# A change to a kernel

A Trainium2 kernel in Tile. Each change is traced through the code before it is run; then its result is given, and at the end why.

## The inputs

From the reference program:

~~~python
D_MODEL = 1024
BATCH = 1
SEQ = 256
DEPTH = 2
N_MIXERS = 3
BLOCK = 128
EPS = 1e-6
NEG = -1e30
SB_HEADS = 16
SB_HEAD_DIM = 64
DIL_GROUPS = ((128, 1), (512, 4), (2048, 16))
DIL_HEADS = 8
DIL_HEAD_DIM = 64
N_BUCKETS = 32
BUCKET_MAX_DIST = 2048
MLA_HEADS = 16
MLA_Q_RANK = 384
MLA_KV_RANK = 256
MLA_NOPE = 64
MLA_ROPE = 32
MLA_V = 64
ROPE_THETA = 10000.0
D_FF = 2816
CONV_W = 3
GRID_W = 64
CTX_LEN = 256
BRANCH_W = 512
NA_HEADS = 8
NA_DH = BRANCH_W // NA_HEADS
NA_WIN_R = 8
NA_WIN_C = 16
DA_HEADS = 4
DA_DH = 64
DA_VD = 2 * DA_DH
DA_QK = DA_HEADS * 2 * DA_DH
GM_GROUPS = 4
GM_CHUNK = 128
GM_GW = BRANCH_W // GM_GROUPS
N_BRANCH = 3
N_EXPERTS = 16
EC_CAPACITY = 2
EXPERT_FF = 1024
Q_BLOCK = 128
ROPE_AXIS = DA_DH // 2
N_MOD = 6
KV_SIZES = (BRANCH_W, BRANCH_W, DA_QK, DA_HEADS * DA_VD)
Q_SIZES = (BRANCH_W, DA_QK, BRANCH_W, BRANCH_W, N_BRANCH * D_MODEL)
KV_COLS = sum(KV_SIZES)
PROJ_COLS = KV_COLS + sum(Q_SIZES)
_drawn_inputs = setup_inputs
def setup_inputs(seed=0):
    out = dict(first_inputs(seed))
    for name, value in second_inputs(seed + 1).items():
        if name != "x":
            out[name + "_2"] = value
    return out
def setup_inputs(seed=0):
    import zlib
    import numpy as np
    out = dict(_drawn_inputs(seed))
    spreads = {}
    factors = {'b_ada_2': 4.487,
     'g_norm1_2': 6.529,
     'g_norm2_2': 8.0,
     'na_rpb_2': 8.0,
     'da_lam_q1_2': 8.0,
     'da_lam_k1_2': 8.0,
     'da_lam_q2_2': 8.0,
     'da_lam_k2_2': 8.0,
     'da_subln_g_2': 8.0,
     'gm_ln_g_2': 8.0,
     'gm_ln_b_2': 8.0,
     'gm_b_s_2': 7.076}
    for name, (base, spread) in spreads.items():
        noise = np.random.default_rng([zlib.crc32(name.encode()), seed]).standard_normal(out[name].shape)
        drawn = base * np.exp(spread * noise) if base else spread * noise
        out[name] = jnp.asarray(drawn.astype(out[name].dtype))
    for name, factor in factors.items():
        out[name] = (out[name] * factor).astype(out[name].dtype)
    return out
~~~

## The kernel

This version passes the check below. Parts that the changes do not touch are left out, as marked.

~~~python
import math
from contextlib import ExitStack
import numpy as np
import concourse.bass as bass
from concourse import mybir
from concourse._compat import with_exitstack
from concourse.masks import make_identity
F32 = mybir.dt.float32
F32R = mybir.dt.float32r
U32 = mybir.dt.uint32
AF = mybir.ActivationFunctionType
ALU = mybir.AluOpType
# ... lines 13 to 15 left out
D = 1024
# ... lines 17 to 59 left out
def model(ctx, tc, I, out):
    nc = tc.nc
    act, dve, pool_e, pe = nc.scalar, nc.vector, nc.gpsimd, nc.tensor
# ... lines 63 to 69 stand in the diff
        return psum.tile([128, 512], F32, name=name, tag="ps")
    def mm3(o, s, m, start, stop):
        pe.matmul(o, s[0], m[0], start=start, stop=False, skip_group_check=True)
        pe.matmul(o, s[0], m[1], start=False, stop=False, skip_group_check=True)
# ... lines 74 to 82 stand in the diff
        dims[-1] = [-step, n]
        return bass.AP(tensor=a.tensor, offset=a.offset + step * (n - 1), ap=dims)
    class Cat:
        def __init__(self, parts, n=4):
            self.parts, self.n = parts, n
        def __getitem__(self, ix):
            k = ix[1]
            if isinstance(k, slice):
                p, k = k.start // self.n, slice(k.start % self.n, (k.stop - 1) % self.n + 1)
            else:
                p, k = k // self.n, k % self.n
            return self.parts[p][(ix[0], k) + tuple(ix[2:])]
    class Flat:
        def __init__(self, parts, c):
            self.parts, self.c = parts, c
        def __getitem__(self, ix):
            _, k, cs = ix if len(ix) == 3 else (*ix, slice(0, self.c))
            a, b = k * self.c + cs.start, k * self.c + cs.stop
            return self.parts[a // 512][:, a % 512:(b - 1) % 512 + 1]
    class Ring:
        def __init__(self, stack, name, n, nh, order=None):
            if order is None:
                self.ps = [opool(stack, name, bufs=n, reuse_waits="tile")]
            else:
                ps = [opool(stack, f"{name}_{i}", reuse_waits="tile") for i in range(n)]
                self.ps = [ps[i] for i in order]
            self.at = 0
            self.h = opool(stack, name + "h", bufs=4 * nh, reuse_waits="tile") if nh else None
        def load(self, src, k, c):
            w = self.ps[self.at % len(self.ps)].tile([128, 2048], F32, name="w", tag="w8")
            self.at += 1
# ... lines 114 to 124 stand in the diff
            f = v.rearrange("p k c -> p (k c)")
            his, los = [], []
            for i in range(4):
                part = f[:, i * 512:i * 512 + 512]
                hi = p.tile([128, 512], F32R, name="wh", tag="wh")
                act.activation(hi, part, AF.Copy)
                lo = p.tile([128, 512], F32R, name="wl", tag="wl")
                dve.tensor_tensor(lo, part, hi.bitcast(F32), op=ALU.subtract)
                his.append(hi)
                los.append(lo)
# ... lines 135 to 140 stand in the diff
    sth = ExitStack()
    st1 = ExitStack()
    ring = Ring(sth, "rA", 3, 2)
    ring0 = ring.ps[0]
    ring.ps = [ring0, ring0, ring0, opool(st1, "rA3", reuse_waits="tile")]
    np_ = opool(st1, "np", reuse_waits="tile")
    st2 = ExitStack()
    ring.ps += [opool(st2, "rA4", reuse_waits="tile"), opool(st2, "rA5", reuse_waits="tile")]
# ... lines 149 to 151 left out
    ident = per.tile([128, 128], F32, name="ident")
# ... lines 153 to 155 left out
    cols = per.tile([128, 128], F32, name="cols")
    cw = [np_.tile([128, 176], F32, name=f"cw{l}") for l in range(2)]
    scT = per.tile([128, 8, 32], F32, name="scT")
    neglam = [per.tile([128, 1], F32, name=f"nl{l}") for l in range(2)]
    gsub = per.tile([128, 2], F32, name="gsub")
    modT = [per.tile([128, 3, 4, 4, 2], F32, name=f"modT{l}") for l in range(2)]
    gtr = [per.tile([128, 512], F32, name=f"gtr{l}") for l in range(2)]
    Amod = [[[per.tile([128, 8], F32, name=f"A{l}{s}{n}") for n in range(2)] for s in range(2)] for l in range(2)]
    rpbr = dram.tile([1, 7568], F32, name="rpbr")
    fdist = dram.tile([24, 384], F32, name="fdist")
# ... lines 166 to 181 stand in the diff
            pool_e.memset(scT, 0.0)
            act.activation(scT[:, :, 0:2], cols[:, 96:112].rearrange("p (r k) -> p k r", r=2), AF.Silu)
            for l in range(2):
                dve.tensor_scalar(gsub[:, l:l + 1], cols[:, 112 + l:113 + l], 1.0 - LAM_INIT[l], None, op0=ALU.mult)
# ... lines 186 to 237 left out
    def weave(*lists, then=None):
        at = [0] * len(lists)
# ... lines 240 to 242 left out
        for _ in range(sum(len(x) for x in lists)):
# ... lines 244 to 299 left out
    def hl_tile(p, tag, n, w, bufs=1):
# ... lines 301 to 304 left out
            return hl_tile(p[0], "hT", 4, S)
# ... lines 306 to 308 left out
        return tuple(Cat(x) for x in zip(hT_part(p, 0), hT_part(p, 1)))
    def norm_T(sp, x, xn, h, A=None, B=None, g=None, ny=None):
        run(norm_units(sp, x, xn, h, A, B, g, ny))
    def norm_units(sp, x, xn, h, A=None, B=None, g=None, ny=None, alone=False):
        def turned(t, c):
            def f():
                ts = slice(t * 128, t * 128 + 128)
# ... lines 316 to 341 left out
        dve.tensor_tensor(lo, src, hi.bitcast(F32), op=ALU.subtract)
    def u_projT(ring, src, h, evac):
        st = {}
# ... lines 345 to 376 left out
    def u_out(ring, src, kt, lhs, acc, last=2, fine=False):
# ... lines 378 to 382 left out
        def mk(ks, ts, ns=None):
# ... lines 384 to 401 left out
    def bcast_row(p, src, n, tag, bufs=1):
# ... lines 403 to 417 left out
        h = hl_tile(np_, "hT", 8, S)
        norm_T(np_, xr, xn, h, g=gb)
        return h, bcast_row(np_, I["norm_gains"][l, n + 1], D, "gb", 2)
    def u_mod(ring, l, g):
        st = {}
        def first():
            st["b"] = bank("b")
            mt = st["mt"] = per.tile([128, 512], F32, name="mt", tag="mt", bufs=1)
# ... lines 426 to 430 left out
        def part(k0):
            def f():
                if k0 == 0:
                    first()
                for k in range(k0, k0 + 2):
                    w = ring.load(I["w_ada_2"][l][k * 128:(k + 1) * 128, g * 2048:(g + 1) * 2048], 1, 2048)
                    for j in range(4):
                        pe.matmul(st["b"][32 * j:32 * j + 32], scT[:, k], w[:, 0, j * 512:j * 512 + 512], start=k == 0,
                                  stop=k == 7, skip_group_check=True)
            return f
        def fin():
            mt = st["mt"]
# ... lines 443 to 449 stand in the diff
            if g == 2:
                act.activation(gtr[l][64:128], mt[64:128], AF.Copy)
            for (gg, j0, n) in ((0, 2, 0), (2, 0, 1)):
# ... lines 453 to 476 left out
    def ev_copy(dst, scale=1.0):
# ... lines 478 to 481 left out
    def stick_breaking(l):
        with ExitStack() as st:
            h, gb = first_norm(l, 0)
            ap = opool(st, "sb", reuse_waits="tile")
# ... lines 486 to 502 left out
            def zz(p):
                def f():
# ... lines 505 to 509 left out
                    for j in range(2):
                        r = slice(64 * j, 64 * j + 64)
                        pe.matmul(bb[j][:, 256:384], kT[r, p, 128:256], qT[r, p, 128:256], start=True, stop=True,
                                  skip_group_check=True)
# ... lines 514 to 556 left out
            zp = opool(st, "sbz", reuse_waits="tile")
# ... lines 558 to 564 left out
            oT += hl_tile(np_, "hT", 8, S)
# ... lines 566 to 573 left out
    def softmax(sp, src, dst, ndim=2, scaled=True):
        nm = sp.tile([128, 1], F32, name="nm", tag="nm", bufs=6)
        dve.tensor_reduce(nm, src, axis=AX.XY if ndim == 3 else AX.X, op=ALU.max, negate=True)
        sm = sp.tile([128, 1], F32, name="sm", tag="sm", bufs=6)
        act.activation(dst, src, AF.Exp, bias=nm, accum_out=sm)
# ... lines 579 to 583 left out
    def dilated(l):
        with ExitStack() as st:
            h, gb = first_norm(l, 0)
            ap = opool(st, "dl", reuse_waits="tile")
# ... lines 588 to 591 left out
            def qk(pp):
                def tiles():
# ... lines 594 to 606 left out
            def ss(hd):
                pp, p2, j = hd // 4, hd // 2 % 2, hd % 2
                def f():
                    qT, kT, tb = QK[pp]
                    r = slice(64 * j, 64 * j + 64)
                    P = PP[hd] = [ap.tile([128, 3, 128], F32, name="P0", tag="P0", bufs=2),
                                  ap.tile([128, 3, 256], F32, name="P1", tag="P1", bufs=2)]
                    b0, b1, b2 = bank("b"), bank("b"), bank("b")
# ... lines 615 to 626 left out
            def tt(hd):
                def f():
                    P = PP[hd]
# ... lines 630 to 640 left out
            def av(p):
                def f():
                    b = bank("b")
                    for g in range(3):
                        for j in range(2):
# ... lines 646 to 649 left out
                            pe.matmul(o[:, 128:256], v[:, g, 1, hc], pt[:, g, 256:384], start=False, stop=g == 2,
                                      skip_group_check=True)
                    if p == 2:
                        oT.append(hl_tile(np_, "hT", 8, S))
# ... lines 654 to 678 left out
    def conv_ffn(l, mid=None):
        with ExitStack() as st:
            hv_ = opool(st, "hv", bufs=8, reuse_waits="tile")
            hd_ = opool(st, "hd", bufs=4, reuse_waits="tile")
            h, gb = first_norm(l, 2)
            ap = opool(st, "ff", reuse_waits="tile")
# ... lines 685 to 687 left out
            def up(ch):
# ... lines 689 to 692 left out
                for f2 in range(2):
# ... lines 694 to 696 left out
                    for i, w in enumerate((wg, wv)):
                        ps = b[:, i * 256:i * 256 + 256]
                        for k in range(8):
                            mm3(ps, sub(w, slice(None), k, slice(f2 * 128, f2 * 128 + 128)), sub(h, slice(None), k), k == 0, k == 7)
                    for i in range(2):
                        ps = b[:, i * 256:i * 256 + 256]
# ... lines 703 to 744 left out
    ring.ps, ring.at = [ring.ps[i % 6] for i in range(ring.at, ring.at + 6) if i % 6 < 4], 0
    late = opool(ctx, "late", side="right")
    xc = late.tile([128, 2, D], F32, name="xc", tag="w8")
    nc.sync.dma_start(xc, I["ctx_2"].rearrange("b (t p) d -> p (b t) d", p=128))
    iota_f = late.tile([128, 512], F32, name="iota_f")
# ... lines 750 to 757 stand in the diff
    pool_e.iota(tokid, pattern=[[128, 2]], base=0, channel_multiplier=1, allow_small_or_imprecise_dtypes=True)
    ones16 = late.tile([16, 128], F32R, name="ones16")
    dve.tensor_scalar(ones16, ident[:16, :], 0.0, 1.0, op0=ALU.mult, op1=ALU.add)
    sh, sh1 = ExitStack(), ExitStack()
    def hps():
        p = opool(sh1, "hp1", reuse_waits="tile", side="right")
        return opool(sh, "hp", reuse_waits="tile", side="right"), p
    hp = hps()
# ... lines 766 to 772 left out
    ring.ps = [ring0]
    X = (xr, xc)
    RT = {}
    def u_route(l, s, sp, half, pieces):
        st = {"r": {}, "h2": {}, "b": {}}
# ... lines 778 to 791 left out
        def sq(t, i):
            def f():
# ... lines 794 to 804 left out
                if i == n - 1:
                    pool_e.tensor_scalar(ss[t][:, 3:4], ss[t][:, i - 1:i], ss[t][:, i:i + 1], EPS, op0=ALU.add, op1=ALU.add)
                    st["r"][t] = rpow(late, ss[t][:, 3:4])
            return f
        def tr(t, i, on_act):
            def f():
                c = pieces[t][i]
# ... lines 812 to 820 stand in the diff
                    dve.tensor_copy(dst, b)
            return f
        def logits(t, i):
            def f():
# ... lines 825 to 831 stand in the diff
            def f():
                if t == 0:
                    st["aff"] = late.tile([128, 2, 16], F32, name="aff", tag="aff")
                aff = st["aff"][:, t]
                dve.scalar_tensor_tensor(aff, st["b"][t][:, 0:16], st["r"][t], BW, op0=ALU.mult, op1=ALU.add)
                mx = late.tile([128, 1], F32, name="mx", tag="mx", bufs=2)
                dve.tensor_reduce(mx, aff, axis=AX.X, op=ALU.max, negate=True)
                sm = late.tile([128, 1], F32, name="smx", tag="smx", bufs=2)
# ... lines 840 to 870 left out
        st = {}
# ... lines 872 to 881 left out
    def u_pieces(s, r, hp, tmp=None):
        xs = {}
        def at(t, n):
# ... lines 885 to 887 left out
        def hi(t, n):
            def f():
                x, h, _ = at(t, n)
# ... lines 891 to 906 left out
        if tmp is not None:
            return xs, [slow(*i) for i in tn]
        return xs, [hi(*i) for i in tn], [lo(*i) for i in tn]
    def u_gather(l, s, xs, engines):
        banks = {}
        def mm(c):
            def f():
# ... lines 914 to 920 stand in the diff
                to = xs["to"](c)
                bv = banks[c].rearrange("p (g e c) -> p g e c", e=to.shape[2], c=32)
                if engines[c % 2] is act:
                    act.activation(to, bv, AF.Identity, scale=Amod[l][s][1][:, c:c + 1], bias=shiftcol(l, s, 1, c))
                else:
                    dve.tensor_scalar(to, bv, Amod[l][s][1][:, c:c + 1], shiftcol(l, s, 1, c), op0=ALU.mult, op1=ALU.add)
            return f
        return [mm(c) for c in range(8)], [ev(c) for c in range(8)]
    def attn_streams(l, hp, tail, ring0=None):
        win = I["w_in_2"][l]
        with ExitStack() as st0:
            if l == 0:
                W8 = opool(st0, "qk", reuse_waits="tile").tile([128, 2, 4, S], F32R, name="qk")
# ... lines 934 to 942 left out
            ep = opool(st0, "ea", reuse_waits="tile")
            wsT = ep.tile([128, 512 + (64, 1088)[l]], F32, name="wsT")[:, :512]
            ring = ring0 or Ring(st0, f"rB{l}", 3, 2)
            sa = opool(st0, "sa", reuse_waits="tile")
            sb = opool(st0, "sb", reuse_waits="tile")
            ap = opool(st0, "at", reuse_waits="tile")
            NS = 5
            NP = 7
# ... lines 951 to 965 left out
            def g_rope(parts, h):
                out, last = [], None
                for k, col, scale in parts:
                    for i in range(2):
# ... lines 970 to 973 left out
                        def fin(st=st, k=k, i=i):
                            raw = st["raw"]
                            b2 = bank("b")
# ... lines 977 to 983 left out
                        last = fin
# ... lines 985 to 1033 left out
            def scores(b, slot, t, nk):
                w, ts = W8[:, slot], slice(t * 128, t * 128 + 128)
# ... lines 1036 to 1038 left out
            def na_units(isx, qT, ks, vs, y):
# ... lines 1040 to 1069 left out
                def tt(hd):
                    def f():
                        P = PP[hd]
# ... lines 1073 to 1103 left out
            def da_units(qT, ks, vs, y):
                nk = len(ks)
                w_ = 256 * nk
                PP, OB, AT = {}, {}, {}
# ... lines 1108 to 1110 left out
                def ss(u):
                    hd, t = divmod(u, 2)
                    def f():
                        P, R = [], []
# ... lines 1115 to 1128 left out
                def ta(u):
                    hd, t = divmod(u, 2)
                    def f():
# ... lines 1132 to 1136 left out
                        at = AT[u] = ap.tile([128, 512], F32, name="aT", tag="P", bufs=NP)
                        act.activation(at[:, :w_], b[:, :w_], AF.Copy)
                    return f
                def av(u):
                    hd, t = divmod(u, 2)
                    def f():
                        at = AT[u]
                        for kt in range(2 * nk):
                            pe.matmul(OB[t][:, hd * 128:hd * 128 + 128], at[:, kt * 128:kt * 128 + 128],
                                      vs[kt // 2][:, kt % 2, hd * 128:hd * 128 + 128], start=kt == 0, stop=kt == 2 * nk - 1,
                                      skip_group_check=True)
# ... lines 1148 to 1236 left out
            def stream(s, h, start, fill, nxt=None, before_out=None):
                between = []
                isx = s == 0
                if isx:
# ... lines 1241 to 1243 left out
                    ks, vs = [kvc[0], kx], [kvc[1], vx]
                else:
                    g1 = g_k(kvc[0], KA, h) + g_v(kvc[1], VA, h)
                    ks, vs = [kvc[0]], [kvc[1]]
# ... lines 1248 to 1265 left out
                yb = []
# ... lines 1267 to 1348 left out
            if l == 0:
# ... lines 1350 to 1352 left out
                xs = {}
                def ctx_pieces():
# ... lines 1355 to 1357 left out
                    xs["G"] = gp.tile([128, 2, 512], F32R, name="G", tag="G")
# ... lines 1359 to 1367 left out
            else:
                W8 = late.tile([128, 2, 4, S], F32R, name="qk", tag="w8")
# ... lines 1370 to 1373 left out
                return stream(0, hx, [], u_mod(ring, 1, 2)), None
    def moe(l, ss, hp, sh, r, tail, ctx=None):
        ns = len(ss)
# ... lines 1377 to 1391 stand in the diff
            rg = mo.tile([128, 32], F32, name="rg")
            def rowsel(sel, p0):
                sv = sel.rearrange("p (r s c) -> p r s c", r=rep, s=ns)
                for s in range(ns):
                    dve.tensor_copy(sv[:, :, s], ident[:, p0 + s:p0 + s + 1, None].to_broadcast([128, rep, 32]))
            rst = ExitStack()
            rp = opool(rst, "rt", reuse_waits="tile", side="right")
            sel16 = rp.tile([16, 2 * ns, rep, ns, 32], F32, name="sel16")
            pool_e.memset(sel16, 0.0)
            def sel(s):
                si = ss.index(s)
                val, ixf = RT[s]
                dve.tensor_scalar(sel16[:, si, :, si], ixf[:, None, :].to_broadcast([16, rep, 32]), float(256 * si), None,
# ... lines 1405 to 1433 stand in the diff
            hb0 = [bank("h") for _ in range(4 if ns == 2 else 1)]
            if ns == 2:
                ctx["to"] = lambda c: xin[:, :, c, :, 1]
                gc, ec = ctx["gather"]
                run([u for c in range(2, 6) for u in (ec[c - 2], gc[c])])
            run(px[:2])
            if ns == 2:
                run([ec[4], gc[6], ec[5], gc[7], ec[6], ec[7]])
            xs["G"] = (ctx["gp"] if ctx else rp).tile([128, 2, 512], F32R, name="G", tag="G")
            oh = u_onehot(0, lambda: per.tile([128, 512], F32R, name="bd", tag="mt", bufs=1), xs["G"])
            run([oh[0], pl[0], oh[1], pl[1], oh[2]])
# ... lines 1445 to 1459 stand in the diff
            for i in range(2):
                for si in range(ns):
                    pe.matmul(brg[:, 16 * i:16 * i + 16], sel16[:, i * ns + si].rearrange("p r s c -> p (r s c)"),
                              ident[:16, :16], start=si == 0, stop=si == ns - 1, skip_group_check=True)
            if ns == 2:
                for q in range(2):
                    r_ = slice(64 * q, 64 * q + 64)
                    dve.tensor_copy(rg[r_, 0:16].rearrange("p (i g) -> p i g", i=2),
# ... lines 1468 to 1472 left out
            ap = opool(st, "ex", reuse_waits="tile")
            gt = ap.tile([128, D], F32, name="gt")
            def pairs(hb):
                Se, yb, last = {}, {}, {}
                def gated(hb):
                    hd = ap.tile([128, 1024], F32, name="hd", tag="hd")
                    for n in range(2):
                        c = slice(n * 512, n * 512 + 512)
                        act.activation(hd[:, c], hb[n], AF.Silu)
                        dve.tensor_tensor(hd[:, c], hb[2 + n], hd[:, c], op=ALU.mult)
                    return hd
                def turned(p, hd):
                    for n in range(2):
# ... lines 1486 to 1520 stand in the diff
                        dve.tensor_scalar(Se[p], iota_f, rg[:, p:p + 1], None, op0=ALU.is_equal)
                    if i % 2 == 0:
                        yb["g"] = per.tile([128, 512], F32, name="yg", tag="mt", bufs=1)
                    yg = yb["g"]
                    xs_ = slice(i * 256, i * 256 + 256)
                    yh = ap.tile([128, 256], F32R, name="yh", tag="yh", bufs=2)
                    yl = ap.tile([128, 256], F32R, name="yl", tag="yl", bufs=2)
                    dve.scalar_tensor_tensor(yg[:, c_], last[i] if p == 7 else yb[p][n][:, c_], rg[:, 8 + p:9 + p], gt[:, xs_], op0=ALU.mult, op1=ALU.mult)
                    evac_hl(yh, yl, yg[:, c_])
                    for s in reversed(ss):
                        for t in range(2):
# ... lines 1532 to 1534 left out
                            pe.matmul(b[:, :256], lhs, yl, start=False, stop=True)
                            x = X[s][:, t, xs_]
                            dve.tensor_tensor(x, x, b[:, :256], op=ALU.add)
                hd = gated(hb)
# ... lines 1539 to 1545 stand in the diff
                            added(p - 2, i)
                    hd = gated(hb)
                    second(p - 1)
                turned(6, hd)
                added(5, 0)
                added(5, 1)
                added(5, 2)
                added(5, 3)
# ... lines 1554 to 1569 stand in the diff
                for n in range(ns):
                    ns_ = slice(n * 512, n * 512 + 512)
                    act.activation(hd[64:128, ns_], hb[n][0:64], AF.Silu)
                    dve.tensor_tensor(hd[64:128, ns_], hb[n][64:128], hd[64:128, ns_], op=ALU.mult)
                return hd
            def second_product(e, hd):
                w2 = I["w_e2_2"][l, e]
                Se = ap.tile([128, 256 * ns], F32R, name="Se", tag="Se", bufs=1)
                dve.tensor_scalar(Se, iota_f[:, :256 * ns], rg[:, e:e + 1], None, op0=ALU.is_equal)
# ... lines 1579 to 1617 stand in the diff
                        c_ = slice(c, c + 256)
# ... lines 1619 to 1625 stand in the diff
                            for t in range(2):
                                b = bank("b")
                                lhs = Se[:, s * 256 + t * 128:s * 256 + t * 128 + 128]
                                pe.matmul(b[:, :256], lhs, yh, start=True, stop=False)
                                pe.matmul(b[:, :256], lhs, yl, start=False, stop=True)
                                x = X[s][:, t, xs_]
                                dve.tensor_tensor(x, x, b[:, :256], op=ALU.add)
            gate_rows(ap, gt, l, 1, rowsel, (lambda: per.tile([128, 512], F32, name="sel", tag="mt", bufs=1)) if ns == 2 else None)
            if ns == 2:
                return pairs(hb0)
            hd = gated(0, hb0)
# ... lines 1637 to 1646 stand in the diff
    tail = ExitStack()
    r, ctx_g = attn_streams(0, hp, tail, ring)
    sth.close()
    moe(0, [0, 1], hp, sh, r, tail, ctx_g)
    sh1.close()
    hp = hps()
    r, _ = attn_streams(1, hp, tail)
# ... lines 1654 to 1668 left out
def kernel(**inputs):
# ... lines 1670 to 1673 left out
    arrays, I = {}, {}
# ... lines 1675 to 1678 left out
    for key, a in arrays.items():
        I[key[3:-5]] = nc.dram_tensor(key, a.shape, mybir.dt.from_np(a.dtype), kind="ExternalInput").ap()
# ... lines 1681 to 1685 left out
~~~

## The check

Each version is built for the chip and then run in the instruction-level simulator with its race detector on. The run must end, and the outputs must be finite and agree with the reference within bounds. A version can fail by a data race, a semaphore race, a deadlock, NaN or inf, wrong values, a read of memory that it has not written, or a refusal by the build. The simulator fills memory that was never written with NaN and refuses most reads of bytes that still belong to an earlier tile. Tile gives a tile its slot at its first write; tiles of one tag take their slots in the order in which the code first writes them, while other ready work may be reordered; a deadlock over slots is found when the kernel is built.

## Change 1, to the kernel above

~~~diff
--- before.py
+++ after.py
@@ -63,7 +63,7 @@
     def opool(stack, name, bufs=1, **kw):
         return stack.enter_context(tc.tile_pool(name=name, bufs=bufs, **kw))
     per = opool(ctx, "per")
-    early = [opool(ctx, f"early{i}", reuse_waits="tile") for i in range(2)]
+    early = opool(ctx, "early", reuse_waits="tile")
     psum = opool(ctx, "psum", bufs=8, space=PSUM)
     dram = opool(ctx, "dram", space=DRAM)
     def bank(name):
@@ -74,9 +74,9 @@
         pe.matmul(o, s[1], m[0], start=False, stop=stop, skip_group_check=True)
     def sub(hl, *ix):
         return hl[0][ix], hl[1][ix]
-    def pair(k, start=0):
-        o = k // 2 * 256 + k % 2 - start
-        return slice(o, o + 255, 2)
+    def quad(k):
+        o = k // 4 * 512 + k % 4
+        return slice(o, o + 509, 4)
     def backwards(a):
         dims = [list(d) for d in a.ap]
         step, n = dims[-1]
@@ -114,11 +114,6 @@
             v = w[:, :k * c].rearrange("p (k c) -> p k c", c=c)
             nc.sync.dma_start(v, src.rearrange("(k p) c -> p k c", p=128))
             return v
-        def load_pairs(self, src):
-            w = self.ps[self.at % len(self.ps)].tile([128, 2048], F32, name="w", tag="w8")
-            self.at += 1
-            nc.sync.dma_start(w, src.rearrange("(p k) c -> p (k c)", k=2))
-            return w.rearrange("p (k c) -> p k c", k=2)
         def split(self, v, p=None):
             p = p or self.h
             c = v.shape[2]
@@ -135,6 +130,57 @@
             return Flat(his, c), Flat(los, c)
         def hl(self, src, k, c, p=None):
             return self.split(self.load(src, k, c), p)
+    class Blocks:
+        def __init__(self, places, first):
+            self.places = [("whole", p) if len(p) == 1 else ("halves", p) for p in places]
+            self.first, self.at, self.tiles = first, 0, {}
+        def halves(self, i):
+            kind, p = self.places[i]
+            if i not in self.tiles:
+                if kind == "whole":
+                    t = p[0].tile([128, 4096], F32, name="w", tag="w16")
+                    self.tiles[i] = [t[:, 0:2048], t[:, 2048:4096], t]
+                else:
+                    self.tiles[i] = [q.tile([128, 2048], F32, name="w", tag="w8") for q in p]
+            return self.tiles[i]
+        def start(self, srcs):
+            assert len(srcs) == self.first and self.at == 0
+            out = [self.halves(i)[:2] for i in range(self.first)]
+            self.at = self.first
+            for j in range(2):
+                for d, src in zip(out, srcs):
+                    nc.sync.dma_start(d[j].rearrange("p (k c) -> p k c", k=2),
+                                      src.rearrange("(p k) c -> p k c", k=4)[:, 2 * j:2 * j + 2])
+            return [self.block(d) for d in out]
+        def block(self, d):
+            return Cat([x.rearrange("p (k c) -> p k c", c=1024) for x in d], 2 if len(d) == 2 else 4)
+        def take(self):
+            n, at, f = len(self.places), self.at, self.first
+            self.at += 1
+            if n <= at < n + f:
+                free = [self.halves(i)[j] for j in range(2) for i in range(f)]
+                return free[2 * (at - n):2 * (at - n) + 2]
+            h = self.halves(at % n)
+            return h[2:] if len(h) == 3 else h
+        def load(self, src):
+            d = self.take()
+            v = src.rearrange("(p k) c -> p k c", k=4)
+            if len(d) == 1:
+                nc.sync.dma_start(d[0], src.rearrange("(p k) c -> p (k c)", k=4))
+            else:
+                for j in range(2):
+                    nc.sync.dma_start(d[j].rearrange("p (k c) -> p k c", k=2), v[:, 2 * j:2 * j + 2])
+            return self.block(d)
+        def load_columns(self, srcs):
+            out, d = [], []
+            for src in srcs:
+                if not d:
+                    t = self.take()
+                    d = [x[:, i:i + 1024] for x in t for i in range(0, x.shape[1], 1024)]
+                w = d.pop(0).rearrange("p (k c) -> p k c", k=4)
+                nc.sync.dma_start(w, src.rearrange("(p k) c -> p k c", k=4))
+                out.append(w)
+            return out
     xr = per.tile([128, 2, D], F32, name="xr")
     for t in range(2):
         nc.sync.dma_start(xr[:, t], I["x"][0, t * 128:t * 128 + 128])
@@ -166,16 +212,16 @@
     b = bank("b")
     nc.sync.dma_start(rows[64:80], I["g_norm1_2"].rearrange("l (c p) -> (l c) p", p=128))
     nc.sync.dma_start(rows[80:96], I["g_norm2_2"].rearrange("l (c p) -> (l c) p", p=128))
-    rows2 = per.tile([128, 512], F32, name="rows2", tag="mt", bufs=1)[0:8, 0:256]
-    nc.sync.dma_start(rows2, I["g_norm2_2"].rearrange("l (i q) -> (l i) q", q=256))
+    rows2 = per.tile([128, 512], F32, name="rows2", tag="mt", bufs=1)[0:4]
+    nc.sync.dma_start(rows2, I["g_norm2_2"].rearrange("l (i q) -> (l i) q", q=512))
     nc.sync.dma_start(rows[96:104], I["c_2"].rearrange("b (c p) -> (b c) p", p=128))
     nc.sync.dma_start(rows[104:112], I["c_ctx_2"].rearrange("(c p) -> c p", p=128))
     nc.sync.dma_start(rows[112:114], I["da_subln_g_2"])
     pe.transpose(b[:, :128], rows, ident)
-    for k in range(2):
-        pe.transpose(b[:, 128 + 8 * k:136 + 8 * k], rows2[:, pair(k)], ident[:8, :8])
+    for k in range(4):
+        pe.transpose(b[:, 128 + 4 * k:132 + 4 * k], rows2[:, quad(k)], ident[:4, :4])
     dve.tensor_copy(cols, b[:, :128])
-    dve.tensor_copy(cols[:, 80:96].rearrange("p (i k) -> p k i", k=2), b[:, 128:144].rearrange("p (k i) -> p k i", k=2))
+    dve.tensor_copy(cols[:, 80:96].rearrange("p (i k) -> p k i", k=4), b[:, 128:144].rearrange("p (k i) -> p k i", k=4))
     def prologue():
         with ExitStack() as st:
             tp = opool(st, "pro", side="right")
@@ -443,7 +489,7 @@
             dve.tensor_tensor(mt, mt, st["b"], op=ALU.add)
             b2 = bank("b")
             for q in range(4):
-                pe.transpose(b2[:, q * 128:q * 128 + 128], mt[:, pair(q) if g else slice(q * 128, q * 128 + 128)], ident)
+                pe.transpose(b2[:, q * 128:q * 128 + 128], mt[:, quad(q) if g else slice(q * 128, q * 128 + 128)], ident)
             dve.tensor_copy(modT[l][:, g], b2.rearrange("p (b j r) -> p b j r", b=4, j=4)[:, :, :, 0:2])
             if g == 1:
                 act.activation(gtr[l][0:64], mt[0:64], AF.Copy)
@@ -750,8 +796,8 @@
     pool_e.iota(iota_f, pattern=[[1, 512]], base=0, channel_multiplier=0, allow_small_or_imprecise_dtypes=True)
     WR = [late.tile([128, 8, 16], F32, name=f"wr{l}") for l in range(2)]
     for l in range(2):
-        nc.sync.dma_start(WR[l].rearrange("p (i k) e -> p i k e", k=2),
-                          I["w_router_2"][l].rearrange("(i p k) e -> p i k e", p=128, k=2))
+        nc.sync.dma_start(WR[l].rearrange("p (i k) e -> p i k e", k=4),
+                          I["w_router_2"][l].rearrange("(i p k) e -> p i k e", p=128, k=4))
     WRA = late.tile([128, 8, 16], F32, name="wra")
     BW = late.tile([128, 16], F32, name="bw")
     tokid = late.tile([128, 2], F32, name="tokid")
@@ -812,9 +858,15 @@
                 b = bank("b")
                 if c.start % 512 == 0:
                     st["h2"][t, c.start // 512] = half()
-                for k in range(c.start // 128, c.stop // 128):
-                    pe.transpose(b[:, k * 128 - c.start:k * 128 - c.start + 128], X[s][:, t, pair(k)], ident)
-                dst, b = st["h2"][t, c.start // 512][:, c.start % 512:(c.stop - 1) % 512 + 1], b[:, :c.stop - c.start]
+                n = (c.stop - c.start) // 4
+                r = slice(c.start % 512 // 4, c.start % 512 // 4 + n)
+                for k in range(4):
+                    o, x = b[r, k * 128:k * 128 + 128], X[s][:, t, c.start + k:c.stop - 3 + k:4]
+                    if r.start:
+                        pe.matmul(o, x, ident, start=True, stop=True, skip_group_check=True)
+                    else:
+                        pe.transpose(o, x, ident)
+                dst, b = st["h2"][t, c.start // 512][r], b[r]
                 if on_act:
                     act.activation(dst, b, AF.Copy)
                 else:
@@ -825,7 +877,7 @@
                 if i == 0:
                     st["b"][t] = bank("b")
                 c = pieces[t][i]
-                for k in range(c.start // 128, c.stop // 128):
+                for k in range(c.start // 512 * 4, c.stop // 512 * 4):
                     pe.matmul(st["b"][t][:, 0:16], st["h2"][t, k // 4][:, k % 4 * 128:k % 4 * 128 + 128], WRA[:, k], start=k == 0, stop=k == 7)
             return f
         def soft(t):
@@ -914,7 +966,7 @@
                 b = banks[c] = bank("b")
                 for t in range(2):
                     for i in range(2):
-                        pe.matmul(b, xs[c // 4][i][:, t, pair(c % 4)], xs["G"][:, t], start=t == 0 and i == 0, stop=t == 1 and i == 1)
+                        pe.matmul(b, xs[c // 4][i][:, t, quad(c % 4)], xs["G"][:, t], start=t == 0 and i == 0, stop=t == 1 and i == 1)
             return f
         def ev(c):
             def f():
@@ -1377,15 +1429,13 @@
         rep = 4 // ns
         M = 32 * ns
         with ExitStack() as st:
+            nb = 7 if ns == 2 else 8
+            ps = [opool(st, f"rE{l}_{i}", reuse_waits="tile") for i in range(nb + ns - 1)]
             if ns == 2:
-                ring = Ring(st, f"rE{l}", 15, 0, [8, 9, 10, 11, 12, 13, 14, 0, 3, 1, 2, 4, 5, 6, 7])
-                ring.ps.append(hp[1])
-                ring.ps[0:0] = early
+                places = [[early]] + [[ps[i]] for i in (4, 5, 6, 0, 1, 2, 3)] + [[ps[7], hp[1]]]
             else:
-                ring = Ring(st, f"rE{l}", 17, 0, [0, 1, 2, 3, 4, 12, 13, 6, 5, 7, 8, 10, 9, 11, 14, 15, 16])
-                ring.ps[0:0] = [late]
-                ring.ps[6:6] = [hp[1]]
-                ring.ps[0:0] = early
+                places = [[early], [ps[0]], [ps[1]], [late, hp[1]]] + [[ps[i]] for i in (6, 2, 3, 4, 5, 7)]
+            blocks = Blocks(places, 4 if ns == 2 else 2)
             mo = opool(st, "mo", reuse_waits="tile")
             G = ns
             xin = mo.tile([128, 16 // G, 8, G, ns, 32], F32, name="xin")
@@ -1405,29 +1455,46 @@
                                   op0=ALU.add)
                 dve.tensor_copy(sel16[:, ns + si, :, si], val[:, None, :].to_broadcast([16, rep, 32]))
             def ld(w, i):
-                return ring.load_pairs(w[i * 256:i * 256 + 256])
-            def first_products(hb, p, i):
-                es = (2 * p, 2 * p + 1)
-                ts = [[ld(I[n][l, e], i) for e in es] for n in ("w_e1_2", "w_e3_2")]
-                for j in range(2):
-                    for kk in range(2):
-                        k = 2 * i + kk
-                        for n in range(2):
-                            for q in range(2):
-                                pe.matmul(hb[2 * j + n][64 * q:64 * q + 64], xin[:, p, k, q].rearrange("p s c -> p (s c)"),
-                                          ts[j][q][:, kk, n * 512:n * 512 + 512], start=k == 0, stop=k == 7, skip_group_check=True)
-            def first_product(hb, e, i):
-                if ns == 2:
-                    return first_products(hb, e, i)
-                t1, t3 = ld(I["w_e1_2"][l, e], i), ld(I["w_e3_2"][l, e], i)
-                for kk in range(2):
-                    k = 2 * i + kk
+                return blocks.load(w[i * 512:i * 512 + 512])
+            F = {}
+            def first_products(hb, p, i, j, ks=range(4)):
+                if (p, i) not in F:
+                    F[p, i] = {}
+                if j not in F[p, i]:
+                    F[p, i][j] = [ld(I["w_e3_2" if j else "w_e1_2"][l, 2 * p + q], i) for q in range(2)]
+                for kk in ks:
+                    k = 4 * i + kk
+                    for n in range(2):
+                        for q in range(2):
+                            pe.matmul(hb[2 * j + n][64 * q:64 * q + 64], xin[:, p, k, q].rearrange("p s c -> p (s c)"),
+                                      F[p, i][j][q][:, kk, n * 512:n * 512 + 512], start=k == 0, stop=k == 7,
+                                      skip_group_check=True)
+            def first_product(hb, e, i, ks=range(4)):
+                if (e, i) not in F:
+                    F[e, i] = [ld(I[n][l, e], i) for n in ("w_e1_2", "w_e3_2")]
+                t1, t3 = F[e, i]
+                for kk in ks:
+                    k = 4 * i + kk
                     lhs = xin[:, e, k, 0, 0]
                     fl = dict(start=k == 0, stop=k == 7, skip_group_check=True)
                     for n in range(2):
                         ns_ = slice(n * 512, n * 512 + 512)
                         pe.matmul(hb[0][32 * n:32 * n + 32], lhs, t1[:, kk, ns_], **fl)
                         pe.matmul(hb[0][64 + 32 * n:96 + 32 * n], lhs, t3[:, kk, ns_], **fl)
+            def opening(hb, u):
+                i, ks = u // 2, range(u % 2 * 2, u % 2 * 2 + 2)
+                if ns == 1:
+                    if u == 0:
+                        F[0, 0] = blocks.start([I[n][l, 0, 0:512] for n in ("w_e1_2", "w_e3_2")])
+                    return first_product(hb, 0, i, ks)
+                if u == 0:
+                    w = blocks.start([I[n][l, q, 0:512] for n in ("w_e1_2", "w_e3_2") for q in range(2)])
+                    F[0, 0] = {0: w[0:2], 1: w[2:4]}
+                if u < 2:
+                    for j in range(2):
+                        first_products(hb, 0, 0, j, ks)
+                else:
+                    first_products(hb, 0, 1, u - 2)
             xs, px, pl = u_pieces(0, r, hp)
             xs["to"] = lambda c: xin[:, :, c, :, 0]
             gx, ex = u_gather(l, 0, xs, (dve, act))
@@ -1445,15 +1512,15 @@
             if ns == 2:
                 sel(1)
             run([gx[0], gx[1], ex[0], ex[1]])
-            first_product(hb0, 0, 0)
+            opening(hb0, 0)
             run([gx[2], gx[3], ex[2], ex[3]])
             run(px[2:])
             run(pl[2:])
-            first_product(hb0, 0, 1)
+            opening(hb0, 1)
             run([gx[4], gx[5], ex[4], ex[5]])
-            first_product(hb0, 0, 2)
+            opening(hb0, 2)
             run([gx[6], gx[7], ex[6], ex[7]])
-            first_product(hb0, 0, 3)
+            opening(hb0, 3)
             sel(0)
             tail.close()
             brg = bank("rg")
@@ -1486,35 +1553,39 @@
                         b = bank("b")
                         for c in range(4):
                             k = 4 * n + c
-                            pe.transpose(b[:, c * 128:c * 128 + 128], hd[:, pair(k) if p < 7 else slice(k * 128, k * 128 + 128)], ident)
+                            pe.transpose(b[:, c * 128:c * 128 + 128], hd[:, quad(k)], ident)
                         act.activation(xin[:, p, 4 * n:4 * n + 4].rearrange("p k q s c -> p k (q s c)"),
                                        b.rearrange("p (k m) -> p k m", k=4), AF.Copy)
-                def quarter(n):
-                    if n == 0:
+                def rows_of(p, k, q):
+                    return xin[:, p, k].rearrange("p q s c -> p (q s c)")[:, 64 * q:64 * q + 64]
+                def last_products(ns_, ks):
+                    if not last:
                         Se[7] = ap.tile([128, 512], F32R, name="Se", tag="Se", bufs=1)
-                    b = bank("y")
-                    w = [ring.load(I["w_e2_2"][l, 14 + q][:, n * 256:n * 256 + 256], 8, 256) for q in range(2)]
-                    for k in range(8):
-                        for q in range(2):
-                            pe.matmul(b[64 * q:64 * q + 64, 0:256],
-                                      xin[:, 7, k].rearrange("p q s c -> p (q s c)")[:, 64 * q:64 * q + 64], w[q][:, k],
-                                      start=k == 0, stop=k == 7, skip_group_check=True)
-                    last[n] = b[:, 0:256]
+                        w2 = [I["w_e2_2"][l, 14 + q] for q in range(2)]
+                        last["w"] = [ld(w, 0) for w in w2]
+                        last["c"] = blocks.load_columns([w[512:1024, n * 256:n * 256 + 256] for n in range(4) for w in w2])
+                    for n in ns_:
+                        if ks[0] == 0:
+                            last[n] = bank("y")[:, 0:256]
+                        for k in ks:
+                            for q in range(2):
+                                w = last["w"][q][:, k, n * 256:n * 256 + 256] if k < 4 else last["c"][2 * n + q][:, k - 4]
+                                pe.matmul(last[n][64 * q:64 * q + 64], rows_of(7, k, q), w, start=k == 0, stop=k == 7,
+                                          skip_group_check=True)
                 def second(p):
                     Se[p] = ap.tile([128, 512], F32R, name="Se", tag="Se", bufs=1)
                     yb[p] = [bank("y") for _ in range(2)]
                     def product(q, w, k, cols):
                         pe.matmul(yb[p][cols.start // 512][64 * q:64 * q + 64, cols.start % 512:(cols.stop - 1) % 512 + 1],
-                                  xin[:, p, k, :].rearrange("p q s c -> p (q s c)")[:, 64 * q:64 * q + 64], w,
-                                  start=k == 0, stop=k == 7, skip_group_check=True)
+                                  rows_of(p, k, q), w, start=k == 0, stop=k == 7, skip_group_check=True)
                     w2 = [I["w_e2_2"][l, 2 * p + q] for q in range(2)]
-                    for i in range(4):
+                    for i in range(2):
                         w = [ld(w2[q], i) for q in range(2)]
-                        for kk in range(2):
+                        for kk in range(4):
                             for n in range(2):
                                 cols = slice(n * 512, n * 512 + 512)
                                 for q in range(2):
-                                    product(q, w[q][:, kk, cols], 2 * i + kk, cols)
+                                    product(q, w[q][:, kk, cols], 4 * i + kk, cols)
                 def added(p, i):
                     n, c_ = i // 2, slice(i % 2 * 256, i % 2 * 256 + 256)
                     if i == 0:
@@ -1539,7 +1610,7 @@
                 for p in range(1, 7):
                     hb = [bank("h") for _ in range(4)]
                     for i in range(4):
-                        first_products(hb, p, i)
+                        first_products(hb, p, i // 2, i % 2)
                         if i == 0:
                             turned(p - 1, hd)
                         if p > 1:
@@ -1554,16 +1625,17 @@
                 second(6)
                 hb = [bank("h") for _ in range(4)]
                 for i in range(4):
-                    first_products(hb, 7, i)
+                    first_products(hb, 7, i // 2, i % 2)
                     added(6, i)
                 turned(7, gated(hb))
-                quarter(0)
-                quarter(1)
+                last_products(range(4), range(4))
+                last_products([0], range(4, 8))
+                last_products([1], range(4, 8))
                 added(7, 0)
-                quarter(2)
+                last_products([2], range(4, 8))
                 added(7, 1)
+                last_products([3], range(4, 8))
                 added(7, 2)
-                quarter(3)
                 added(7, 3)
             def gated(e, hb):
                 hd = ap.tile([128, 512 * ns], F32, name="hd", tag="hd")
@@ -1579,39 +1651,36 @@
                 b = bank("b")
                 hT = ap.tile([128, 8, M], F32, name="hT", tag="hT", bufs=1)
                 for c in range(4 * ns):
-                    pe.transpose(b[:, c * 64:c * 64 + 64], hd[64:128, pair(c) if e < 15 else slice(c * 128, c * 128 + 128)],
+                    pe.transpose(b[:, c * 64:c * 64 + 64], hd[64:128, quad(c)],
                              ident[64:128, 64:128])
                 if ns == 2:
                     act.activation(hT.rearrange("p k m -> p (k m)"), b, AF.Copy)
                 else:
                     act.activation(hT.rearrange("p (n c) m -> p c n m", n=2), b[:, 0:256].rearrange("p (c n m) -> p c n m", n=2, m=32),
                                    AF.Copy)
-                yb = [bank("y") for _ in range(2)]
-                def product(q, w, k, cols, kk, last):
-                    pe.matmul(yb[cols.start // 512][M * q:M * q + M, cols.start % 512:(cols.stop - 1) % 512 + 1], hT[:, k], w,
-                              start=kk == 0, stop=last, skip_group_check=True)
                 ng = 128 // M
                 per_g = 8 // ng
+                w = [ld(w2, 0)]
+                def product(to, k, w):
+                    q, kk = divmod(k, per_g)
+                    pe.matmul(to[M * q:M * q + M], hT[:, k], w, start=kk == 0, stop=kk == per_g - 1, skip_group_check=True)
                 if e < 15:
-                    w2t = {}
-                    for j in range(per_g // 2):
-                        for q in range(ng):
-                            i = q * per_g // 2 + j
-                            w2t[i] = ld(w2, i)
+                    yb = [bank("y") for _ in range(2)]
+                    y = [yb[i // 2][:, i % 2 * 256:i % 2 * 256 + 256] for i in range(4)]
+                    w.append(ld(w2, 1))
                     for kk in range(per_g):
                         for n in range(2):
-                            cols = slice(n * 512, n * 512 + 512)
                             for q in range(ng):
                                 k = q * per_g + kk
-                                product(q, w2t[k // 2][:, k % 2, cols], k, cols, kk, kk == per_g - 1)
+                                product(yb[n], k, w[k // 4][:, k % 4, n * 512:n * 512 + 512])
                 else:
-                    for n in range(4):
-                        cols = slice(n * 256, n * 256 + 256)
-                        w = ring.load(w2[:, cols], 8, 256)
-                        for kk in range(per_g):
-                            for q in range(ng):
-                                k = q * per_g + kk
-                                product(q, w[:, k], k, cols, kk, kk == per_g - 1)
+                    y = [bank("y")[:, 0:256] for _ in range(4)]
+                    wc = blocks.load_columns([w2[512:1024, n * 256:n * 256 + 256] for n in range(4)])
+                    for i in range(2):
+                        for n in range(4):
+                            for kk in range(per_g):
+                                for k in (2 * i * per_g + kk, (2 * i + 1) * per_g + kk):
+                                    product(y[n], k, wc[n][:, k - 4] if i else w[0][:, k, n * 256:n * 256 + 256])
                 for n in range(2):
                     yg = per.tile([128, 512], F32, name="yg", tag="mt", bufs=1)
                     for c in range(0, 512, 256):
@@ -1619,7 +1688,7 @@
                         xs_ = slice(n * 512 + c, n * 512 + c + 256)
                         yh = ap.tile([128, 256], F32R, name="yh", tag="yh", bufs=2)
                         yl = ap.tile([128, 256], F32R, name="yl", tag="yl", bufs=2)
-                        dve.scalar_tensor_tensor(yg[:, c_], yb[n][:, c_], rg[:, 16 + e:17 + e], gt[:, xs_], op0=ALU.mult,
+                        dve.scalar_tensor_tensor(yg[:, c_], y[2 * n + c // 256], rg[:, 16 + e:17 + e], gt[:, xs_], op0=ALU.mult,
                                                  op1=ALU.mult)
                         evac_hl(yh, yl, yg[:, c_])
                         for s in reversed(ss):
@@ -1637,10 +1706,8 @@
             for e in range(1, 16):
                 hb = [bank("h") for _ in range(ns)]
                 first_product(hb, e, 0)
+                second_product(e - 1, hd)
                 first_product(hb, e, 1)
-                second_product(e - 1, hd)
-                first_product(hb, e, 2)
-                first_product(hb, e, 3)
                 hd = gated(e, hb)
             second_product(15, hd)
     gp = opool(sh, "gp", reuse_waits="tile", side="right")
~~~

### Trace

1. Hunks in order.
 - `early` becomes one pool instead of two.
 - `pair` becomes `quad` (stride 4 inside 512).
 - `load_pairs` goes; the class `Blocks` arrives (16 KiB tiles of tag `w16`, or two `w8` halves).
 - `rows2` becomes 4 rows of 512, with four transposes into `b[:, 128:144]` and then `cols[:, 80:96]`.
 - `modT` transposes use `quad` for g > 0.
 - `WR` is loaded with k=4.
 - `tr` writes partition slices of `b` and `h2`; `logits` runs only at the ends of 512 columns.
 - `u_gather` uses `quad`.
 - `moe` gets new pools and places, `first_products` per j, a cached `F`, and `opening`.
 - The opening sequence calls `opening(hb0, 0..3)`.
 - `pairs` gets `last_products` and a new `second`; `second_product` and the single-stream loop are reordered.

2. `quad(k)` gives `k//4*512 + k%4`, 128 elements at step 4. For k=0 it is 0..508, for k=5 it is 513..1021, for k=7 it is 515..1023. So chunk k, partition p is feature 512*(k//4)+4p+k%4. `ld` takes rows `w[i*512:i*512+512]` as `(p k) c`, k=4, hence feature 512i+4p+kk, with `k = 4 * i + kk`. The layouts agree. `WR` uses `(i p k) e`, the same formula.

3. `rows2` row l*2+i holds half i of layer l. The transpose for k puts column 128+4k+(2l+i). The copy with `"p (i k) -> p k i", k=4` sends it to 80+(2l+i)*4+k, which is 80+8l+chunk. Both shapes are [128, 4, 4]. The identity is `ident[:4, :4]` for four input rows. `mt[:, quad(q)]` yields the same order for `modT`. No mismatch.

4. `tr`: for a piece [256, 512), n=64 and r=64..127. For k=3 the slice 259:512:4 has 64 elements. Partition 64+j receives feature 256+4j+3, which is 4(64+j)+3, as `quad(3)` needs. The output at `b[64:128]` starts in column tile 64, which is legal for 64 columns. `pe.matmul(o, x, ident)` computes x.T @ ident, the transpose. The copy moves `b[r]` into `[r]` of the half, the same partitions. `logits` for [256, 512) runs k 0..3, for [512, 768) range(4, 4), which is empty, and for [768, 1024) k 4..7; start and stop fall at k=0 and k=7. The piece lists are left out; pieces of 256 or 512 work.

5. `Blocks` at ns=2: nine places and f=4. `start` takes places 0 to 3; at=4..7 take whole places; at=8 takes the two halves `[ps[7], hp[1]]`; at=9 takes free[0:2], the first halves of places 0 and 1; at=12 takes the second halves of places 2 and 3; at=13 takes place 4; at=18 takes place 0 whole again. Is a block overwritten before its program-order reads? The most blocks outstanding are the four of `start`, plus two per later call, or four in `last_products`. Each is read before nine more takes, so the reuse is an ordinary write after read, which Tile orders.

6. Space at ns=2: before, 15+1+2 slots of 8 KiB, 144 KiB. After, 7*16 + 8 + 8 + 16 = 144 KiB. At ns=1: before, 17+1+1+2 slots, 168 KiB; after, 8*16 + 16 + 16 = 160 KiB. No growth in ring memory.

7. ns=1 has ten places, f=2. at=10 takes both first halves and at=11 both second halves; at=12 takes place 2. `opening` there uses `i, ks = u // 2, range(u % 2 * 2, u % 2 * 2 + 2)`: u=0 reads k 0,1; u=1 reads 2,3; u=2 reads 4,5; u=3 reads 6,7. That matches the chunks gathered between the calls.

8. ns=2, which is `moe(0, [0, 1], ...)`. For u=0 and u=1, `first_products(hb, 0, 0, j, ks)` reads k 0,1 and 2,3 for both j. For u=2 the branch is `first_products(hb, 0, 1, u - 2)`, with no `ks`. The default is `ks=range(4)`, so i=1 gives k = 4, 5, 6, 7 and j=0. The lhs is `xin[:, p, k, q].rearrange("p s c -> p (s c)")`, with both streams in it. Are chunks 6 and 7 in `xin` by then?

9. The printed sequence is `run([gx[4], gx[5], ex[4], ex[5]])`, `opening(hb0, 2)`, `run([gx[6], gx[7], ex[6], ex[7]])`, `opening(hb0, 3)`. `ex` is `[ev(c) for c in range(8)]`; `ev(c)` writes `to = xs["to"](c)`, which is `xin[:, :, c, :, 0]`. So stream 0 of chunk 6 is written only by `ex[6]`, after `opening(hb0, 2)`. Stream 1 of chunks 6 and 7 is in place, by `ec[6]` and `ec[7]`, through `xin[:, :, c, :, 1]`. That is a different 32-column part of the same lhs.

10. Could anything else write `xin[:, 0, 6, q, 0]` first? The tile is made in this `moe` call by `mo.tile(... name="xin")`. The other printed writer is the activation in `turned`, which comes after `hd = gated(hb)` and so after the opening. No memset of `xin` is printed, and both gather evacuations are tied to their c. Could Tile move `ex[6]` ahead? It derives dependencies from the access history in trace order: the read at u=2 comes first, so `ex[6]` becomes a write after read and waits for those matmuls. The order is fixed, and the read meets bytes that no instruction has written for this tile.

11. What the read meets: `mo` is a pool opened inside `moe`, and its bytes may have belonged to earlier pools. Either they hold an earlier tile, whose read is refused, or they were never written and hold NaN. Both are the read of unwritten memory, and it is met at the matmul itself, k=6 of the first pair, before any output.

12. Remaining places. `last_products`: four `y` banks are opened with k 0..3; each then takes k 4..7 from columns 2n+q, rows `w[512:1024]`; 8 sources use two takes of four 1024-column parts. Stop falls at k=7 before `added(7, n)` reads. Four `y` banks leave four for the `b` banks of `added`; each `added` frees its banks in order. `Se[7]` is made before `added(7, 0)` fills it.

13. `second_product` at ns=1: M=32, ng=4, per_g=2. `divmod(k, 2)` gives the quadrant and start/stop per quadrant. For e=15, i=0 covers k 0,2,1,3 and i=1 covers 4,6,5,7, from `w[0]` and `wc[n]`. `hd[64:128, quad(c)]` with c 0..3 fits 512 columns, and `k = 4n+c` agrees with the `hT` rearrangement. Nothing wrong there.

14. `u_gather`: `gx[0]` now needs all 512 columns of the first half instead of 256. `gx[2]` and `gx[3]` already ran before `px[2:]`, and `xs[c // 4]` is a half, so `px[:2]`, `pl[0]` and `pl[1]` supply it. The bodies of the pieces are partly left out; the calls agree.

15. Weighing: layouts, ring order, space and the single-stream path close. The one fault is certain on every schedule: in layer 0, `opening(hb0, 2)` multiplies chunks 6 and 7 of `xin` before `ex[6]` and `ex[7]` write stream 0. Forecast: the run stops at a read of unwritten bytes.

Verdict before the run: it reads memory that it has not written, or goes out of bounds (chance of passing: 3 in 100).

### Result

The version read memory that it had not written, or went out of bounds.

~~~text
RuntimeError: Attempt to read data for sbuf tensor xin_14976 (id: 2528) accessed memory that's potentially conflicting with
  - s4_14184 (line 1004, id: 2402)
~~~

## Trying a fix

Steps 8 to 11 found this fault: the tensor `xin_14976` in the message is the `xin` tile of step 10, and `s4_14184` is the earlier tile of step 11, whose bytes still lie there. The repair must put `ex[6]` and `ex[7]` before `opening(hb0, 2)`.

~~~diff
--- before.py
+++ after.py
@@ -1519,6 +1519,6 @@
             opening(hb0, 1)
             run([gx[4], gx[5], ex[4], ex[5]])
+            run([gx[6], gx[7], ex[6], ex[7]])
             opening(hb0, 2)
-            run([gx[6], gx[7], ex[6], ex[7]])
             opening(hb0, 3)
             sel(0)
~~~

All eight chunks of stream 0 are now written before `opening(hb0, 2)` reads k 4 to 7; stream 1 was already complete. Openings 0 and 1 read only chunks 0 to 3, written before them. At `ns == 1` the swap merely delays k 4 and 5. Takes, tiles and space totals stay the same, and four `hb0` banks leave four for the gathers. The remaining risk is a later fault the stop hid, in ring reuse, `last_products` or layer 1. Chance of passing: 80 in 100.

The patched version passed the check.

The run confirms the order; the patched version was not run on a chip. The patch cures the fault. At `ns == 1` the swap was not needed: there `opening(hb0, 2)` reads only k 4 and 5, and it now stands after the gather of 6 and 7 in the code. "must put `ex[6]` and `ex[7]` before" is too strong: reading k 4 and 5 for both j at u=2, and 6 and 7 at u=3, in `opening` is another place, untested.

## Why change 1 failed

Every chunk of `xin` that a call reads has to be written earlier in program order, because Tile orders a write traced after the read behind it. That is how the trace's dependencies arise, so no schedule could rescue the failing order.

In the earlier kernel each of the four calls read only two chunks (`k = 2 * i + kk`), so gathering 6 and 7 just before the fourth call was early enough.

A chip would be harmed too, by the code's own order: the first product of pair 0 would multiply stale SBUF bytes for two chunks of stream 0, in the j=0 half (`w_e1_2`); the j=1 call follows the gather. Not run on a chip.

The trace in hindsight. The forecast of the trace was right. Steps 8 and 9 decided it. The result settles the either-or of step 11: the bytes belonged to an earlier tile; they were not simply never written.

Step 5's "Each is read before nine more takes" does not by itself make the reuse safe. The blocks of `start` come round sooner: at=9 is only the sixth take after it and already hands out the first halves of places 0 and 1. What protects them is that the `w_e1_2` and `w_e3_2` blocks of pair 0 are loaded by at=7 and read in program order before those takes. The patched version leaves this ring order as it was.

Steps 4 and 14 lean on left-out piece lists.

To carry over. When a change makes a call read more of a tile, list for each call the chunks its loop now reads, default arguments included, and check that the write of each chunk stands earlier in the code than its read.
